# A change to a kernel

A Trainium2 kernel in raw Bass. Each change is traced through the code before it is run; then its result is given, and at the end why.

## The inputs

From the reference program:

~~~python
D_MODEL = 1024
BATCH = 1
SEQ = 256
DEPTH = 2
GRID_W = 64
CTX_LEN = 256
EPS = 1e-6
MLA_HEADS = 8
Q_LORA = 256
KV_LORA = 128
QK_NOPE = 64
QK_ROPE = 32
V_HEAD = 64
QK_HEAD = QK_NOPE + QK_ROPE
ROPE_BASE = 10000.0
Q_BLOCK = 128
FNET_GROUPS = 4
FNET_GROUP_DIM = 64
FNET_C = FNET_GROUPS * FNET_GROUP_DIM
CONV_C = 256
CONV_W = 31
N_BRANCH = 3
PEER_HEADS = 8
N_KEYS = 128
N_EXPERTS = N_KEYS * N_KEYS
D_KEY = 128
PEER_TOPK = 16
PEER_CHUNK = 128
KV_IN = KV_LORA + QK_ROPE
REST_SPLITS = [Q_LORA, Q_LORA + FNET_C, Q_LORA + FNET_C + 2 * CONV_C]
IN_COLS = KV_IN + Q_LORA + FNET_C + 2 * CONV_C + N_BRANCH * D_MODEL
HEAD_DIM = 64
N_HEADS = D_MODEL // HEAD_DIM
SWA_Q_HEADS = N_HEADS // 2
SWA_KV_HEADS = max(1, SWA_Q_HEADS // 4)
MOBA_HEADS = N_HEADS - SWA_Q_HEADS
SWA_WIDTH = SWA_Q_HEADS * HEAD_DIM
SWA_KV_WIDTH = SWA_KV_HEADS * HEAD_DIM
MOBA_WIDTH = MOBA_HEADS * HEAD_DIM
MIX_WIDTH = SWA_WIDTH + MOBA_WIDTH
SWA_WINDOW = 128
SWA_BLOCK = 128
MOBA_BLOCK = 256
def setup_inputs(seed=0):
    out = dict(first_inputs(seed))
    for name, value in second_inputs(seed + 1).items():
        if name != "x":
            out[name + "_2"] = value
    return out
def setup_inputs(seed=0):
    import zlib
    import numpy as np
    out = dict(_drawn_inputs(seed))
    spreads = {}
    factors = {'ctx': 3.669,
     'g_norm1': 6.839,
     'g_ckv': 8.0,
     'g_cq': 8.0,
     'g_qn': 8.0,
     'g_kn': 8.0,
     'b_dw': 6.181,
     'g_cln': 8.0,
     'b_cln': 8.0,
     'g_norm2': 4.405,
     'ada_b_2': 8.919,
     'mix_b_in_2': 20.298,
     'attn_sinks_2': 18.407,
     'group_gain_2': 22.096,
     'norm_pre_2': 6.517,
     'norm_post_2': 7.055}
    for name, (base, spread) in spreads.items():
        noise = np.random.default_rng([zlib.crc32(name.encode()), seed]).standard_normal(out[name].shape)
        drawn = base * np.exp(spread * noise) if base else spread * noise
        out[name] = __import__('jax').numpy.asarray(drawn.astype(out[name].dtype))
    for name, factor in factors.items():
        out[name] = (out[name] * factor).astype(out[name].dtype)
    return out
~~~

## The kernel

This version passes the check below. Parts that the changes do not touch are left out, as marked.

~~~python
import math
from collections import deque
from contextlib import contextmanager
import concourse.bass as bass
import numpy as np
from concourse import mybir
F32 = mybir.dt.float32
U32 = mybir.dt.uint32
ALU = mybir.AluOpType
ACT = mybir.ActivationFunctionType
AX = mybir.AxisListType.X
P = 128
D = 1024
KD = D // P
S = 256
EPS = 1e-6
LOW = -3.0e38
H1, NOPE, ROPE, VH = 8, 64, 32, 64
QK = NOPE + ROPE
QL, KVL = 256, 128
KV_IN = KVL + ROPE
FC, CC, TAPS = 256, 256, 31
PAD = TAPS // 2
IN1 = KV_IN + QL + FC + 2 * CC + 3 * D
ZG0 = KV_IN + QL + FC + 2 * CC
NKEY, TOPK = 128, 16
# ... lines 27 to 33 stand in the diff
TB = 8
DFF = 2816
FCH = 256
HA, HKV, HB, HD = 8, 2, 8, 64
NFM = 13
VW = HKV * HD + HB * HD
NEG = -1e30
EARLY = 24
LATE_W = 384
A_G1, A_G2, A_BMOD, A_GCKV, A_GCQ, A_WDW, A_BDW, A_GCLN, A_BCLN, A_N = (
    0, 8, 16, 64, 65, 67, 67 + 2 * TAPS, 69 + 2 * TAPS, 71 + 2 * TAPS, 73 + 2 * TAPS)
B_BADA, B_PRE, B_POST, B_BIN, B_GG, B_N = 0, 72, 96, 120, 120 + NFM, 128 + NFM
class Signal:
    def __init__(self, sem):
        self.sem, self.n = sem, 0
def done(eng, ins, sig):
    sig.n = sig.n + 1
    ins.then_inc(sig.sem, 1)
    eng.wait_ge(sig.sem, sig.n)
def pairs(eng, n, body):
    for s in range(min(n, 2)):
        body(0, s, True)
    if n // 2 > 1:
        with eng.Fori(1, n // 2) as i:
            body(i, 0, False)
            body(i, 1, False)
    if n % 2 and n > 1:
        body(n // 2, 0, False)
def root(act, powered, after, n, x):
    act.wait_ge(after.sem, n)
    act.activation(x, x, ACT.Sqrt).then_inc(powered.sem, 1)
class Program:
    def __init__(self, nc, a, out, scratch):
        self.nc, self.a, self.out, (self.scratch, self.kept, self.later_gates) = nc, a, out, scratch
        self.held = []
        self.n_phase = 0
        self.n_buffers = 0
    def sb(self, name, shape, dt=F32):
        self.n_buffers += 1
        c = self.nc.sbuf_tensor(f"{name}_{self.n_buffers}", shape, dt)
        t = c.__enter__()
        self.held.append(c)
        return t
    def release(self, to):
        while len(self.held) > to:
            self.held.pop().__exit__(None, None, None)
    @contextmanager
    def phase(self, *names, ahead=None):
        nc = self.nc
        self.n_phase += 1
        sems = [nc.alloc_semaphore(f"p{self.n_phase}_{n}") for n in (*names, "ahead")]
        signals = [Signal(s) for s in sems]
        landed = signals.pop()
        self.ahead = (ahead, landed) if ahead else None
        with nc.Block() as block:
            yield block, *signals
            if self.ahead:
                @block.sync
                def _(sp):
                    self.fetch(sp)
        nc.clear_and_free_semaphores(sems)
        nc.all_engine_barrier()
    def fetch(self, sp):
        if self.ahead:
            (start, landed), self.ahead = self.ahead, None
            sp.wait_ge(landed.sem, 16 * start(sp, landed))
    def request(self, sp):
        (start, landed), self.ahead = self.ahead, None
        return landed, 16 * start(sp, landed)
    def first_unit(self, weights, width=512):
        def start(sp, landed):
            slot = self.wring[:, 0, 0:KD * width].rearrange("p (k n) -> p k n", k=KD)
            sp.dma_start(slot, weights(0)).then_inc(landed.sem, 16)
            return 1
        return start
    def memory(self):
        nc, sb = self.nc, self.sb
        self.psc = nc.psum_tensor("ps", [P, 8, 512], F32)
        self.ps = self.psc.__enter__()
        self.held.append(self.psc)
# ... lines 114 to 130 left out
        nc, a, ps, mod, xT, ident = self.nc, self.a, self.ps, self.mod, self.xT, self.ident
# ... lines 132 to 204 left out
        nc, ps, xT, mod, mT = self.nc, self.ps, self.xT, self.mod, self.qT
# ... lines 206 to 288 left out
        nc, ps, a, xT, hT = self.nc, self.ps, self.a, self.xT, self.hT
# ... lines 290 to 857 left out
        nc, ps, hT, branch = self.nc, self.ps, self.hT, self.branch
# ... lines 859 to 953 left out
        nc, ps, hT, branch, xT, mod = self.nc, self.ps, self.hT, self.branch, self.xT, self.mod
# ... lines 955 to 1182 left out
        nc, ps, a, hT = self.nc, self.ps, self.a, self.hT
# ... lines 1184 to 1336 left out
        nc, ps, a, ident, wring = self.nc, self.ps, self.a, self.ident, self.wring
# ... lines 1338 to 1671 left out
    def memory_gather(self):
# ... lines 1673 to 1680 left out
        self.diag = sb("diag", [P, 3, GRP - min(BYDVE), P])
# ... lines 1682 to 1689 left out
    def experts(self, l, weights):
        tiles = 2
        nc, ps, a, ident = self.nc, self.ps, self.a, self.ident
# ... lines 1693 to 1697 left out
        def by_dve(G):
            return BYDVE[G // NG]
# ... lines 1700 to 1727 left out
        def mixed_banks(t):
            return 2 * (t % 2)
# ... lines 1730 to 1734 left out
        with self.phase("turned", "hready", "dotted", "gelud", "weighed", "summed", "diagd", "mixed", "joined", "turned2",
# ... lines 1736 to 1738 left out
                block, turned, hready, dotted, gelud, weighed, summed, diagd, mixed, joined, turned2,
# ... lines 1740 to 1744 left out
            def _(pe):
# ... lines 1746 to 1751 left out
                def turn_acc(t):
                    pe.wait_ge(joined.sem, 2 * (t + 1))
# ... lines 1754 to 1772 left out
                def mix(G, before):
                    t, n, d = G // NG, G % NG, by_dve(G)
                    for i in range(GRP - d):
                        pe.wait_ge(diagd.sem, before + (i + 1))
                        for b in range(2):
                            m = nc.tensor.matmul(ps[:, mixed_banks(t) + b, :], diag[:, G % 3, i, :], v_of(G, d + i)[:, b * 512:(b + 1) * 512],
# ... lines 1779 to 1835 left out
            def _(act):
# ... lines 1837 to 1864 left out
                def join_first():
                    act.wait_ge(mixed.sem, pe_before(NG))
                    for b in range(2):
                        nc.scalar.activation(acc[:, 0, b * 512:(b + 1) * 512], ps[:, mixed_banks(0) + b, :], ACT.Copy).then_inc(joined.sem, 1)
                self.norm_act(act, 0, rooted, scaled, normed)
                for h in range(H1):
                    act.wait_ge(full.sem, h + 1)
                    if h >= 2:
                        act.wait_ge(sfull.sem, h - 1)
                    nc.scalar.activation(qp[:, h % 2, :], ps[:, h % 4, 0:S], ACT.Copy).then_inc(copied.sem, 1)
                    if h == 0:
                        out(0)
                    elif h > 1:
                        out(h - 1)
                    if h == 3:
                        copy_h(0)
                out(H1 - 1)
                exp_part(0)
                exp_part(1)
                copy_h(1)
                for G in range(ALL):
                    if quiet(G):
                        q0, q1 = quiet(G)
                        each = GRP - by_dve(G)
                        with act.Fori(0, (q1 - q0) // 3) as i:
                            for x in range(3):
                                bend(q0 + x, i * (3 * GRP) + GRP * (q0 + x))
                                spread_out(q0 + x, i * 3 + (q0 + x), i * (3 * each) + pe_before(q0 + x - 3))
                    elif not inside(G):
                        bend(G, GRP * G)
                        for i, when in TAIL_AT.items():
                            if when == G:
                                exp_part(i)
                        spread_out(G, G, pe_before(G - 3) if G >= 3 else None)
                    if G == NG:
                        join_first()
                    for h in row_at.get(G, ()):
                        copy_row(h)
            @block.sync
            def _(sp):
                sp.dma_start(slot(1), weights(1)).then_inc(w1.sem, 16)
                for G in range(ALL):
                    if G in row_at:
                        if row_at[G][0] == 0:
                            sp.wait_ge(listed.sem, len(PARTS))
                            sp.dma_start(bias_of_bucket, a["rel_bias"]).then_inc(tabled.sem, 16)
                            sp.dma_start(distances, a["distance_rows"]).then_inc(tabled.sem, 16)
                            sp.dma_start(self.wring[32:34, 0, 4096:4096 + 16 * P], a["mask_of_head"]).then_inc(tabled.sem, 16)
                        for h in row_at[G]:
                            sp.wait_ge(rowed.sem, h + 1)
                            sp.dma_start(self.scratch[h, 0:P * 512].rearrange("(p j) -> p j", j=512),
                                         bias_row[:, h % 4, :]).then_inc(stored[h % 4].sem, 16)
                for k in range(4):
                    sp.wait_ge(stored[k].sem, 64)
            @block.vector
            def _(dve):
                v = nc.vector
                def dot(G):
                    t, n = G // NG, G % NG
                    if n == 0:
                        dve.wait_ge(hready.sem, 2 * (t + 1))
                    for j in range(GRP):
                        dve.wait_ge(landed[at_of(G, j)].sem, 16 * (G // 3 + 1))
                        v.tensor_tensor_reduce(out=junk[:], in0=u_of(G, j), in1=htok[:, t % 2, :], scale=1.0, scalar=0.0,
                                               op0=ALU.mult, op1=ALU.add, accum_out=dots[:, G % 3, j:j + 1]).then_inc(dotted.sem, 1)
                        dve.wait_ge(dotted.sem, GRP * G + j + 1)
                def weigh(G):
                    t, n, s = G // NG, G % NG, G % 3
                    dve.wait_ge(gelud.sem, G + 1)
                    v.tensor_tensor(wgt[:, s, :], wgt[:, s, :], gate[:, t, n * GRP:(n + 1) * GRP], ALU.mult).then_inc(weighed.sem, 1)
                    dve.wait_ge(weighed.sem, G + 1)
                def add_up(G):
                    t, n = G // NG, G % NG
                    o = acc[:, t % 2, :]
                    for j in range(by_dve(G)):
                        w = wgt[:, G % 3, j:j + 1]
                        if n == 0 and j == 0:
                            ins = v.tensor_scalar(o, v_of(G, j), w, None, ALU.mult)
                        else:
                            ins = v.scalar_tensor_tensor(o, v_of(G, j), w, o, ALU.mult, ALU.add)
                        ins.then_inc(summed.sem, 1)
                        dve.wait_ge(summed.sem, dve_before(G) + j + 1)
                def join(t):
                    dve.wait_ge(mixed.sem, pe_before(NG * (t + 1)))
                    for b in range(2):
                        o = acc[:, t % 2, b * 512:(b + 1) * 512]
                        v.tensor_tensor(o, o, ps[:, mixed_banks(t) + b, :], ALU.add).then_inc(joined.sem, 1)
                def residual(t):
                    dve.wait_ge(turned2.sem, t + 1)
                    for k in range(KD):
                        x = xT[:, k, t * P:(t + 1) * P]
                        done(dve, v.scalar_tensor_tensor(x, ps[:, 6 + k // 4, (k % 4) * P:(k % 4 + 1) * P],
                                                         mod[:, 5 * KD + k, t // 2:t // 2 + 1], x, ALU.mult, ALU.add), added)
                def head_lists(h):
                    dve.wait_ge(first.sem, h + 1)
                    for g in (2 * h, 2 * h + 1):
                        self.route_list(dve, routed, g)
                    self.route_sums(dve, routed, slice(h, h + 1))
                    self.route_head(dve, routed, h)
                def pick_part(i):
                    t, heads = PARTS[i]
                    self.route_shift(dve, shifted, t, heads)
                    for part in range(3):
                        self.route_pick(dve, routed, part, heads)
                    self.route_ids(dve, routed, 0, t, heads, listed)
                def gate_part(i):
                    t, heads = PARTS[i]
                    self.route_gate(dve, routed, exped, t, i + 1, heads)
                def route_ahead(G):
                    if G in HEAD_AT:
                        head_lists(HEAD_AT[G])
                    elif LIST_FROM <= G < LIST_FROM + 8:
                        if G == LIST_FROM:
                            dve.wait_ge(rest.sem, H1)
                        for g in (2 * (G - LIST_FROM), 2 * (G - LIST_FROM) + 1):
                            self.route_list(dve, routed, g, later[:, g // 2, g % 2 * NKEY:(g % 2 + 1) * NKEY])
                    elif HEADS_FROM <= G < HEADS_FROM + 4:
                        if G == HEADS_FROM:
                            self.route_sums(dve, routed, slice(0, H1))
                        for h in (2 * (G - HEADS_FROM), 2 * (G - HEADS_FROM) + 1):
                            self.route_head(dve, routed, h)
                    for i, when in TAIL_AT.items():
                        if when == G:
                            pick_part(i)
                            gate_part(i)
                self.norm_dve(dve, 0, affd, rooted, scaled)
                for h in range(2):
                    head_lists(h)
                    pick_part(h)
                for G in range(ALL):
                    if row_at.get(G, (1,))[0] == 0:
                        dve.wait_ge(tabled.sem, 48)
                        done(dve, v.tensor_copy(spread_bias[0:32], bias_of_bucket.unsqueeze(2).to_broadcast([32, 16, P])), spread)
                    dot(G)
                    if G == NG + 1:
                        residual(0)
                    if G == 0:
                        gate_part(0)
                        gate_part(1)
                    route_ahead(G)
                    weigh(G)
                    add_up(G)
                join(tiles - 1)
                residual(tiles - 1)
    def first_layer(self, l, both):
        nc, a = self.nc, self.a
        T = 2 * S if both else S
        hT = self.hT
        mods = self.modulation_weights(a["w_mod"][0])
        if l == 0:
            self.opening(a["cols_first"][0], mods, 4, A_BMOD)
        base = len(self.held)
        self.memory_route()
        mixer = len(self.held)
        self.memory_mixer()
        load = self.merge_unit(l)[1]
        self.mixer(l, T, mods if l == 0 else None)
        def w_of(name):
            return lambda j: a[name][l, :, bass.ds(j * 512, 512)].rearrange("(k p) n -> p k n", p=P)
        ada = self.modulation_weights(a["ada_w"][l], 1)
        later = (ada, 1 + l, EARLY // KD, 2)
        if both:
            self.merge(l, S, S, self.first_unit(w_of("w_out")), later)
            self.residual_out(w_of("w_out"), S, self.first_unit(w_of("w_query")))
            self.memory_scores_first()
            self.scores_first(l, 2, w_of("w_query"), False, ahead=lambda sp, landed: load(sp, 0, 0, landed))
            self.merge_routing(l, w_of("w_out"), self.first_unit(w_of("w_query")))
            self.scores_first(l, 0, w_of("w_query"), True, mods=self.modulation_weights(a["w_mod"][1]))
            self.release(mixer)
            self.memory_hybrid()
# ... lines 2035 to 2062 left out
        nc, ps, a, ones, ident, cond = self.nc, self.ps, self.a, self.ones, self.ident, self.cond
# ... lines 2064 to 2907 left out
~~~

## The check

Each version is built for the chip and then run in the instruction-level simulator with its race detector on. The run must end, and the outputs must be finite and agree with the reference within bounds. A version can fail by a data race, a semaphore race, a deadlock, NaN or inf, wrong values, a read of memory that it has not written, or a refusal by the build. The simulator fills memory that was never written with NaN and refuses most reads of bytes that still belong to an earlier tile. The race detector takes semaphore waits and drains, with what follows from them, as order. Queue order serves between TensorE's matmuls and transposes, except in the row-tile case below; on another engine it does not order a compute instruction's write after an earlier compute instruction's read, whatever the distance. It also counts as data races, when nothing orders them, two engines on one PSUM bank and 32-partition quadrant, reads included; two matmuls from different row tiles of one tiling mode into one bank and quadrant; and two Pool instructions in which different Q7 cores both read or both write the same 16 partitions, the cores being counted from each operand's start partition. A wait on an engine's compute instruction covers its earlier compute instructions. Most reads of SBUF or PSUM bytes last written under another tensor's name are refused, padding included.

## Change 1, to the kernel above

~~~diff
--- before.py
+++ after.py
@@ -27,7 +27,7 @@
 NEXP = NKEY * NKEY
 COLS = H1 * TOPK
 GRP = 4
-BYDVE = (0, 2)
+BYDVE = (0, 0)
 PAIRS, OWN = 12, 8
 FIRST_OWN, FIRST_PAIRS, LAG = 4, 8, 2
 FIRSTS = 16
~~~

### Trace

1. The diff has one hunk: `BYDVE = (0, 2)` becomes `BYDVE = (0, 0)`. It is read by `by_dve(G)`, which returns `BYDVE[G // NG]`, and by the width of `diag`, `GRP - min(BYDVE)`. Through `by_dve` it alters `mix` (PE), `spread_out` (ACT), `each`, `add_up` (DVE), and the counts `pe_before` and `dve_before`. It touches `diag`, `acc`, mixed banks 2 and 3, and the semaphores `diagd`, `mixed` and `summed`.

2. Size of `diag`. Before, `GRP - min(BYDVE)` is 4 - 0 = 4, and after it is 4 - 0 = 4. The shape stays `[P, 3, 4, P]` and no space is added. For tile 1, `diag[:, G % 3, i, :]` now runs i = 0..3 instead of 0..1, and both ranges are inside 4. Index range and SBUF total are fine.

3. Trips of `mix`. For tile 0, G = 0 has d = 0 and i = 0..3, as before. For tile 1, G = NG has d = 0 instead of 2, so i = 0..3 and the operand is `v_of(G, d + i)` = `v_of(G, 0..3)`, all four rows of the group. Each i waits for `before + (i + 1)` on `diagd`. With 4 diagonals per group in both tiles, the count before group G should be 4G. The definition of `pe_before` and the body of `spread_out` are left out. Their calls use `pe_before(G - 3)` and `each = GRP - by_dve(G)`, so both are parameterised by the same function, and tile 0 already exercises d = 0. In the ACT loop the stride is `i * (3 * each)` = 12 per three groups, which agrees with four matmul steps per group. No mismatch shows in the printed lines.

4. The `summed` count. In tile 1, `for j in range(by_dve(G))` is now `range(0)`: no instruction, no increment of `summed`, and no DVE wait on it. Could another engine wait for a count that never comes? The waits of the fetching engine are left out. `dve_before` would be zero everywhere, and tile 0 already passes with zero in its groups. A hang cannot be shown from the printed lines.

5. Who writes `acc[:, 0, :]`? The printed writers are `add_up`, `join_first` and `join`. For t = 0, `add_up` is empty in both versions. At `if G == NG`, `join_first` waits `pe_before(NG)` on `mixed`, then copies `ps[:, mixed_banks(0) + b, :]` into `acc[:, 0, ...]` with `ACT.Copy`. It only writes `acc`, and it increments `joined` twice. `turn_acc(0)` waits for joined 2. Tile 0 is complete.

6. Who writes `acc[:, 1, :]`? Before the change, at G = NG, n = 0 and j = 0, `ins = v.tensor_scalar(o, v_of(G, j), w, None, ALU.mult)` writes all 1024 columns of slot t % 2 = 1. Later trips add to it with `scalar_tensor_tensor`. After the change, that first write is not emitted, nor is any middle trip, nor the last at G = 2 * NG - 1. `join_first` writes only slot 0.

7. Then the DVE reaches `join(tiles - 1)` = `join(1)`. It waits `pe_before(2 * NG)` on `mixed`, then for b = 0 and 1 issues `v.tensor_tensor(o, o, ps[:, mixed_banks(1) + b, :], ALU.add)` with `o = acc[:, 1, ...]`. The first input is slot 1, which nothing printed in this phase has written. Is there a special case for a tile with no DVE part? `join` has no branch on `by_dve`, and no act-side copy exists for tile 1. The read is unconditional.

8. What do those bytes hold? The allocation of `acc` is left out. `sb` gives each buffer a fresh name with `n_buffers`, and phases release and reallocate memory, so the bytes are either never written (NaN) or last written under another tensor's name, which is refused. Had an earlier call left data in the same tensor, the result would be stale values, but the first call would still meet unwritten bytes. An unseen zeroing of `acc` is unlikely, since the first instruction of the old path overwrites it with `tensor_scalar` rather than accumulating.

9. PSUM check: tile 1 mixes into banks 2 and 3 (`2 * (t % 2)`), and tile 0 into banks 0 and 1. The ACT read of banks 0 and 1 is held by `mixed`. No new conflict of banks appears before `join(1)`.

10. Weighing. The accumulator of the second tile loses its initial write while `join(1)` still reads it, on every schedule. The forecast is a refused read of unwritten or foreign bytes. NaN is the next likeliest form if the read itself is tolerated, and stale finite values come after that if the buffer aliases something written.

Verdict before the run: it reads memory that it has not written, or goes out of bounds (chance of passing: 3 in 100).

### Result

The version read memory that it had not written, or went out of bounds.

~~~text
RuntimeError: Attempt to read data for sbuf tensor acc_82 (id: 87) accessed memory that's potentially conflicting with
  - proj_77 (line 74, 
~~~

## Trying a fix

Steps 6 to 8 found it: `acc_82` (id 87) is the `acc` that `join(1)` reads, and `proj_77` (line 74, text cut) is the foreign name step 8 foresaw. `join` must write slot 1 outright when its tile has no DVE rows.

~~~diff
--- before.py
+++ after.py
@@ -1949,5 +1949,9 @@
                     for b in range(2):
                         o = acc[:, t % 2, b * 512:(b + 1) * 512]
-                        v.tensor_tensor(o, o, ps[:, mixed_banks(t) + b, :], ALU.add).then_inc(joined.sem, 1)
+                        if by_dve(NG * t):
+                            ins = v.tensor_tensor(o, o, ps[:, mixed_banks(t) + b, :], ALU.add)
+                        else:
+                            ins = v.tensor_copy(o, ps[:, mixed_banks(t) + b, :])
+                        ins.then_inc(joined.sem, 1)
                 def residual(t):
                     dve.wait_ge(turned2.sem, t + 1)
~~~

With no DVE rows, the copy moves the whole sum of tile 1 from banks 2 and 3 into both halves of slot 1, behind the same wait on `mixed`, and still raises `joined` twice. No space is added. The remaining risk is a left-out wait or release of gathered rows that relied on `summed` in tile 1; tile 0 already runs with none, so a pass is likely. Chance of passing: 83 in 100.

The patched version passed the check.

The pass confirms that a plain write in `join` closes the refused read and that the changed counts end without a hang or race in the simulator; the patched version was not run on a chip. It cures the fault, keeps all of the change and adds no wait. The `if by_dve(NG * t)` branch is not taken at the present setting, so the run tested only the copy. The forecast's risk in left-out waits was a guess that the pass dispels.

## Why change 1 failed

The rule is the check's: most reads of SBUF or PSUM bytes last written under another tensor's name are refused, and so was this one. Before the change, `v.tensor_scalar(o, v_of(G, j), w, None, ALU.mult)` at n == 0, j == 0 wrote slot 1 before `join(1)` added to it.

By the code a chip would be harmed too: the add would put leftover bytes into tile 1's result (not run). The message, which is cut, names `proj_77` as a tensor that they may belong to.

The trace in hindsight. The forecast was right. Steps 6 and 7 decided it: no write of slot 1, then an unconditional add that reads it. Step 8 gives a false ground: "phases release and reallocate memory". The printed `phase` frees only semaphores; buffers are freed by `release`, as in `self.release(mixer)`. Its alternative of bytes under another name is what the message shows. Step 3's count from `pe_before` and step 4's "`dve_before` would be zero everywhere" rest on left-out definitions. Since the patched version passes, the new counts leave no hang in the simulator. That pass also settles the step 9 bank question there.

To carry over. When a constant sets an engine's share of a sum to zero, find which instruction of that share first wrote the accumulator, and check whether the later join adds to it or copies over it.
